# A change to a kernel

A Trainium2 kernel in Tile. Each change is traced through the code before it is run; then its result is given, and at the end why.

## The inputs

From the reference program:

~~~python
D_MODEL = 1024
BATCH = 1
SEQ = 256
DEPTH = 2
DEC_BATCH = 8
DEC_SEQ = 1
PAST_LEN = 256
PAGE_SIZE = 128
N_A_LAYERS = DEPTH // 2
N_B_LAYERS = DEPTH - N_A_LAYERS
S5_GROUP = 16
S5_GROUPS = D_MODEL // S5_GROUP
S5_STATE = 64
DT_MIN = 1e-3
DT_MAX = 1e-1
D_FF = 4 * D_MODEL
HEAD_DIM = 64
N_Q_HEADS = D_MODEL // HEAD_DIM
N_KV_HEADS = 4
Q_PER_KV = N_Q_HEADS // N_KV_HEADS
N_BRANCH = 3
CMP_BLOCK = 32
SEL_BLOCK = 64
N_SEL = 16
WINDOW = 512
CMP_HIDDEN = 4 * HEAD_DIM
Q_BLOCK = 64
ROPE_THETA = 10000.0
RMS_EPS = 1e-6
FORCE_SCORE = 1e3
kernel_name = 's5_nsa_yoco_decoder_step'
~~~

The reference program's inputs, by name, type and shape:

~~~text
x_prompt: float32 [1, 256, 1024]
x_sample: float32 [8, 1, 1024]
cache_cmp_kv: float32 [20, 128, 2, 4, 64]
cache_slc_kv: float32 [20, 128, 2, 4, 64]
cache_win_kv: float32 [8, 256, 2, 4, 64]
state_s5: float32 [1, 8, 64, 64, 2]
page_table: int32 [8, 2]
norm_mix: float32 [2, 1024]
norm_mlp: float32 [2, 1024]
w_up: float32 [2, 1024, 4096]
w_down: float32 [2, 4096, 1024]
s5_a_re: float32 [1, 64, 64]
s5_a_im: float32 [1, 64, 64]
s5_log_dt: float32 [1, 64]
s5_b_re: float32 [1, 64, 64, 16]
s5_b_im: float32 [1, 64, 64, 16]
s5_c_re: float32 [1, 64, 16, 64]
s5_c_im: float32 [1, 64, 16, 64]
s5_d: float32 [1, 1024]
s5_w_glu: float32 [1, 1024, 2048]
kv_norm: float32 [1024]
w_kv: float32 [1024, 1536]
k_norm: float32 [3, 64]
cmp_pos: float32 [2, 32, 64]
cmp_w1: float32 [2, 2048, 256]
cmp_w2: float32 [2, 256, 64]
nsa_w_in: float32 [1, 1024, 1072]
q_norm: float32 [1, 64]
nsa_w_o: float32 [1, 1024, 1024]
~~~

## The kernel

This version passes the check below. Parts that the changes do not touch are left out, as marked.

~~~python
import math
from contextlib import ExitStack
import numpy as np
import concourse.bass as bass
import concourse.tile as tile
from concourse import mybir
from concourse.masks import make_identity
NEG = -1e30
def _rope_tab(pos):
    f = np.power(np.float32(10000.0), -np.arange(32, dtype=np.float32) / np.float32(32)).astype(np.float32)
    a = np.asarray(pos, np.float32)[:, None] * f[None]
    c, s = np.cos(a), np.sin(a)
    return np.concatenate([c, c], 1), np.concatenate([-s, s], 1)
def shape_constants():
    p = np.arange(128)
    d = {}
    d["mask4"] = (p[:, None] // 32 == np.arange(4)[None]) * 1.0
    d["tri"] = np.where(p[None, :] <= p[:, None], 0.0, NEG)
    d["bone"] = (p[:, None] // 64 == p[None, :] // 64) / 64.0
    rot = np.zeros((128, 128))
    for m in range(128):
        if m % 64 < 32:
# ... lines 23 to 30 left out
    d["cs256"] = np.stack([np.tile(c[0], 2), np.tile(np.abs(s[0]) * np.sign(s[0][63] if s[0][63] else 1), 2)], 1)
    d["cs256"][:, 1] = np.tile(np.concatenate([s[0][32:], s[0][32:]]), 2)
# ... lines 33 to 58 left out
def small_constants():
    p = np.arange(128)
    t = p % 64 // 16
    return np.concatenate([t[:, None] == t[None], p[:, None] == 16 * np.arange(4)[None],
                           p[:, None] % 16 == np.arange(16)[None],
                           (p // 16 % 2)[:, None] == np.arange(2)[None]], 1).astype(np.float32)
# ... lines 65 to 67 left out
AF = mybir.ActivationFunctionType
ALU = mybir.AluOpType
AX = mybir.AxisListType
PSUM = bass.MemoryType.PSUM
PI = math.pi
EPS = 1e-6
NT = 264
class Ctx:
    pass
def mult(eng, out, a, b):
    eng.tensor_tensor(out, a, b, ALU.mult)
EXPC = (0.4999999403953552, 0.16666419804096222, 0.04166772961616516, 0.008374846540391445, 0.0013859227765351534)
def exp_acc(nc, pool, out, x, shape):
    V = nc.vector
    t, k, r, q = (pool.tile(shape, F32, tag=f"ex{i}", name=f"ex{i}") for i in range(4))
    s2 = pool.tile(shape, I32, tag="ex4", name="ex4")
# ... lines 84 to 93 left out
def rsqrt_steps(nc, pool, out, v, shape, bufs=None):
    V = nc.vector
    y = pool.tile(shape, F32, tag="rs0", name="rs0", bufs=bufs)
    a = pool.tile(shape, F32, tag="rs1", name="rs1", bufs=bufs)
    s = pool.tile(shape, I32, tag="rs2", name="rs2", bufs=bufs)
# ... lines 99 to 109 left out
def rsqrt_bits(nc, pool, out, v, shape, bufs=None):
    for _ in rsqrt_steps(nc, pool, out, v, shape, bufs):
        pass
def together(a, b, nb=1):
    for _ in a:
        for _ in range(nb):
            next(b, None)
    for _ in b:
        pass
F = dict(n=2, o=7, q=4, r=5)
def s5_stage(K, filler):
    nc, A, O = K.nc, K.A, K.O
    ident, ps = K.ident, K.ps
    V, S, G = nc.vector, nc.scalar, nc.gpsimd
    p, sm, tp = K.s5p, K.s5s, K.s5t
    TT = V.tensor_tensor
    def e8(shape, name, dt=F32):
        return K.e8.tile(shape, dt, tag="e8", name=name)
    tl = sm.tile([128, 1], F32, name="tl")
    S.activation(tl, K.ones[:, 0:1], AF.Sin)
    al = sm.tile([128, 3, 32], F32, name="al")
    nc.sync.dma_start(al, A["s5_al"])
    K.ptab = sm.tile([1, 16], I32, name="ptab")
    nc.sync.dma_start(K.ptab, A["page_table"])
    Bl = p.tile([128, 2, 2, 16, 16], F32, name="Bl")
    gB = p.tile([128, 2, 16, 16], F32, name="gB")
    nc.scalar.dma_start(Bl, A["s5_b"])
    nc.scalar.dma_start(gB, A["s5_gain"])
    K.fs = fs = e8([128, 2336], "fs")
# ... lines 139 to 141 left out
    Cl = p.tile([128, 2, 2, 16, 16], F32, name="Cl")
    nc.scalar.dma_start(Cl, A["s5_c"])
    U = e8([128, 2, 8, 2, 73], "U")
# ... lines 145 to 153 left out
    Bb = p.tile([128, 2, 16, 32], F32, name="Bb")
    V.memset(Bb, 0.0)
    Fb = p.tile([128, 4, 2, 16, 32], F32, name="Fb")
    def zero(t, n):
        S.activation(t, K.ones[:, 0:1].to_broadcast([128, n]), AF.Copy, scale=0.0)
# ... lines 159 to 162 left out
    dt = sm.tile([128, 32], F32, name="dt")
    exp_acc(nc, sm, dt, al[:, 2], [128, 32])
    ad = sm.tile([128, 2, 32], F32, name="ad")
    TT(ad, al[:, 0:2], dt.unsqueeze(1).to_broadcast([128, 2, 32]), ALU.mult)
    ard, aid = ad[:, 0], ad[:, 1]
    kf = sm.tile([128, 32], F32, name="kf")
    MAGIC = 12582912.0
    V.tensor_scalar(kf, aid, 1.0 / (2 * PI), MAGIC, ALU.mult, ALU.add)
    V.tensor_scalar(kf, kf, MAGIC, None, ALU.subtract)
    rs = sm.tile([128, 2, 32], F32, name="rs")
# ... lines 173 to 179 left out
    PIF = 3.1415925
    V.tensor_scalar(r, r, PIF, -PIF, ALU.min, ALU.max)
    sc = sm.tile([128, 2, 32], F32, name="sc")
# ... lines 183 to 185 left out
    mag = sm.tile([128, 32], F32, name="mag")
    exp_acc(nc, sm, mag, ard, [128, 32])
    den = sm.tile([128, 32], F32, name="den")
    t0 = sm.tile([128, 32], F32, name="t0")
    t1 = sm.tile([128, 32], F32, name="t1")
    am1 = sm.tile([128, 32], F32, name="am1")
# ... lines 192 to 195 left out
    def table(n, name):
        return tuple(sm.tile([128, n, 2, 2, 16], F32, name=f"{name}{i}") for i in "xrq")
    def swapped(x):
        return x[:, :, :, ::-1]
    def as_mult(T, a, b, act=False):
        x, r_, q_ = (t[:, a:b].rearrange("p k h r s -> p (k h) r s") for t in T)
        n = 2 * (b - a)
        re = x[:, :, 0:1].to_broadcast([128, n, 2, 16])
        if act:
            S.activation(r_, re, AF.Copy)
            S.activation(q_[:, :, 0], x[:, :, 1], AF.Copy, scale=-1.0)
            S.activation(q_[:, :, 1], x[:, :, 1], AF.Copy)
        else:
            V.tensor_copy(r_, re)
            V.tensor_scalar(q_[:, :, 0], x[:, :, 1], -1.0, None, ALU.mult)
            V.tensor_copy(q_[:, :, 1], x[:, :, 1])
    def tmul(T, o, a, y, n):
        x, r_, q_ = T
        w = sm.tile([128, n, 2, 2, 16], F32, tag="tw", name="tw")
        TT(x[:, o:o + n], x[:, a:a + n], r_[:, y:y + 1].to_broadcast([128, n, 2, 2, 16]), ALU.mult)
        TT(w, swapped(x)[:, a:a + n], q_[:, y:y + 1].to_broadcast([128, n, 2, 2, 16]), ALU.mult)
        TT(x[:, o:o + n], x[:, o:o + n], w, ALU.add)
    PT = PX, PR, PQ = table(5, "p")
# ... lines 219 to 223 left out
    t2 = sm.tile([128, 32], F32, name="t2")
# ... lines 225 to 231 left out
    ZR = sm.tile([128, 2, 2, 16], F32, name="ZR")
    ZQ = sm.tile([128, 2, 2, 16], F32, name="ZQ")
# ... lines 234 to 246 left out
    CQ = sm.tile([128, 4, 2, 2, 16], F32, name="CQ")
# ... lines 248 to 252 left out
    def gain(h):
        TT(Bl[:, h], Bl[:, h], gB[:, h].unsqueeze(1).to_broadcast([128, 2, 16, 16]), ALU.mult)
    def big(shape):
        n = int(np.prod(shape[1:]))
        return tp.tile([128, 2048], F32, tag="big", name="big")[:, 0:n]
    def powers_in(h):
        E[h] = e8([128, 2, 16, 4, 16], f"E{h}")
        e3[h] = p.tile([128, 2, 16, 16], F32, tag="e3", name="e3")
# ... lines 261 to 272 left out
    def bbar_block(h):
        for b in range(2):
            hs = slice(64 * b, 64 * b + 64)
            S.activation(Bb[hs, :, :, 16 * b:16 * b + 16], e3[h][hs], AF.Copy)
    def transpose_in(h):
        ET[h] = e8([128, 8, 2, 128], f"ET{h}")
        ETf = ET[h].rearrange("p q r x -> p (q r) x")
        for i in range(0, 16, 4):
            pt = ps("tr")
            for j in range(4):
                q, ri = (i + j) // 2, (i + j) % 2
                nc.tensor.transpose(pt[:, 128 * j:128 * j + 128],
                                    E[h][:, ri, 2 * q:2 * q + 2].rearrange("p a t c -> p (a t c)"), ident)
            S.activation(ETf[:, i:i + 4], pt[:, 0:512].rearrange("p (n x) -> p n x", x=128), AF.Copy)
    St = K.e16.tile([128, 2, 32, 73], F32, tag="e16", name="St")
# ... lines 288 to 308 left out
    def powers_out(h):
        Fc[h] = e8([128, 4, 2, 16, 16], f"Fc{h}")
        sh = [128, 4, 2, 16, 16]
        kb = lambda x: x[:, 1:5, h].unsqueeze(4).to_broadcast(sh)
        TT(Fc[h], Cl[:, h].unsqueeze(1).to_broadcast(sh), kb(PR), ALU.mult)
        w = big(sh).rearrange("p (k r s c) -> p k r s c", k=4, r=2, c=16)
        TT(w, Cl[:, h, ::-1].unsqueeze(1).to_broadcast(sh), kb(PQ), ALU.mult)
        TT(Fc[h], Fc[h], w, ALU.add)
    def expand(h, a, n):
        for b in range(2):
            hs = slice(64 * b, 64 * b + 64)
            S.activation(Fb[hs, :, :, a:a + n, 16 * b:16 * b + 16].rearrange("p k r s c -> p (k r) s c"),
                         Fc[h][hs, :, :, a:a + n].rearrange("p k r s c -> p (k r) s c"), AF.Copy)
    Kb = [None, None]
    dgn = sm.tile([128, 8], F32, name="dgn")
    dsk = sm.tile([128, 8, 16], F32, name="dsk")
# ... lines 325 to 345 left out
    SX = sm.tile([128, 9, 3, 32], F32, name="sx")
    def scan_tables():
        hs2 = lambda t: t.rearrange("p (h s) -> p h s", h=2)
        V.tensor_copy(hs2(SX[:, 1, 1]), PX[:, 4, :, 0])
        V.tensor_copy(hs2(SX[:, 1, 2]), PQ[:, 4, :, 0])
        V.tensor_copy(hs2(SX[:, 1, 0]), PX[:, 4, :, 1])
        for o, n in ((2, 1), (3, 2), (5, 4)):
            x, y = SX[:, o:o + n, 1:3], o - 1
            w = sm.tile([128, 4, 2, 32], F32, tag="tw", name="sw")[:, 0:n]
            TT(x, SX[:, 1:1 + n, 1:3], SX[:, y:y + 1, 1:2].to_broadcast([128, n, 2, 32]), ALU.mult)
            TT(w, SX[:, 1:1 + n, 2:0:-1], SX[:, y:y + 1, 0:3:2].to_broadcast([128, n, 2, 32]), ALU.mult)
            TT(x, x, w, ALU.add)
            V.tensor_scalar(SX[:, o:o + n, 0], SX[:, o:o + n, 2], -1.0, None, ALU.mult)
    def step(dst, src, n, i):
        sh = [128, 2, 32, n]
        w = tp.tile([128, 2048], F32, tag="big", name="big")
        a, b_ = (w[:, 512 * i:512 * i + 512].rearrange("p (r s n) -> p r s n", r=2, n=8)[:, :, :, 0:n] for i in range(2))
        x, o = St[:, :, :, src:src + n], St[:, :, :, dst:dst + n]
        TT(a, x, SX[:, i, 1:2].to_broadcast([128, 2, 32]).unsqueeze(3).to_broadcast(sh), ALU.mult)
        TT(b_, x[:, ::-1], SX[:, i, 0:3:2].unsqueeze(3).to_broadcast(sh), ALU.mult)
        TT(o, o, a, ALU.add)
        TT(o, o, b_, ALU.add)
    def up():
        for i in range(1, 7):
            step(16 + 8 * i, 8 + 8 * i, 8, 1)
        step(9, 64, 7, 1)
    def carry():
        for s in range(1, 7):
            step(9 + s, 8 + s, 1, 8)
    def down(s0, n):
        sl = slice(s0, s0 + n)
        for r_ in (0, 1):
            for rev in (0, 1):
                w = big([128, n, 7, 7]).rearrange("p (s i x) -> p s i x", i=7, x=7)
                c = St[:, r_ ^ rev, sl, 9:16].unsqueeze(2).to_broadcast([128, n, 7, 7])
                m = SX[:, 1:8, 2 * r_ if rev else 1, sl].rearrange("p i s -> p s i").unsqueeze(3).to_broadcast([128, n, 7, 7])
                o = St[:, r_, sl, 16:72].rearrange("p s (i x) -> p s i x", x=8)[:, :, :, 1:8]
                TT(w, c, m, ALU.mult)
                TT(o, o, w, ALU.add)
    yh, yl = [None], [None]
    def conv(ft, py):
        for d in range(4):
            nc.tensor.matmul(py[:, 8 + 64 * d if d else 0:NT], Kb[ft // 4][:, ft % 4, d],
                             xh[:, ft, 8 if d else 0:NT - 64 * d], start=(d == 0), stop=False)
    def from_states(ft, py):
        for t in range(4):
            for ri in range(2):
                for qd in range(4):
                    sl = 4 * (ft % 4) + qd
                    c0 = 8 if t else 0
                    nc.tensor.matmul(py[32 * qd:32 * qd + 32, c0 + 64 * t:72 + 64 * t], Fb[:, t, ri, sl],
                                     St[:, ri, 16 * (ft // 4) + sl, c0:72], start=False, stop=(t == 3 and ri == 1))
        ge = tp.tile([128, NT], F32, tag="ge", name="ge", bufs=2)
        S.activation(ge, py[:, 0:NT], AF.Gelu_apprx_tanh)
        S.activation(yh[0][:, ft], ge, AF.Copy)
        return ge
# ... lines 402 to 405 left out
    vm = sm.tile([128, 73], F32, name="vm")
    V.tensor_reduce(vm, pm[:, 0:511].rearrange("p (k n) -> p n k", k=7), AX.X, ALU.add)
    V.tensor_scalar(vm, vm, 1.0 / 1024, EPS, ALU.mult, ALU.add)
    rB = sm.tile([128, 73], F32, name="rB")
    rsqrt_bits(nc, sm, rB, vm, [128, 73])
    def scaled(h):
        u = U[:, h].rearrange("p q b n -> p (q b) n")
        TT(u, u, rB.unsqueeze(1).to_broadcast([128, 16, 73]), ALU.mult)
# ... lines 414 to 422 left out
    rb = sm.tile([128, NT], F32, name="rb")
# ... lines 424 to 446 left out
    for ft in range(6):
# ... lines 448 to 450 left out
    for ft in (6, 7):
# ... lines 452 to 454 left out
    def rests(fts):
        for ft in fts:
            TT(yl[0][:, ft], ges[ft], yh[0][:, ft].bitcast(F32), ALU.subtract)
# ... lines 458 to 462 left out
        for ft in range(s0 // 4, (s0 + n) // 4):
# ... lines 464 to 472 left out
    def finals():
# ... lines 474 to 485 left out
        X = fs[:, 1536:1632].rearrange("p (k s) -> p k s", k=3)
# ... lines 487 to 491 left out
        V.tensor_scalar(fin[:, 1], fin[:, 1], -1.0, None, ALU.mult)
        nc.sync.dma_start(O["s5_prompt"], fs[:, 1888:1952])
        yield
    K.finals = finals()
    filler(1000)
    return yh[0], yl[0]
def wload(K, src):
    raw = K.wr.tile([128, 8, 128], F32, tag="raw", name="raw")
    K.nc.sync.dma_start(raw, src)
    return raw
def wsplit(K, raw, n=8, parts=None):
    nc = K.nc
    for c in range(0, n, 4):
        h = K.wh.tile([128, 4, 128], F32R, tag="wh", name="wh")
        l = K.wh.tile([128, 4, 128], F32R, tag="wl", name="wl")
        for cols, src in parts or [(slice(0, 128), raw)]:
            nc.scalar.activation(h[:, :, cols], src[:, c:c + 4], AF.Copy)
            nc.vector.tensor_tensor(l[:, :, cols], src[:, c:c + 4], h[:, :, cols].bitcast(F32), ALU.subtract)
        for k in range(4):
            yield c + k, h[:, k], l[:, k]
def mm3(nc, out, wh, wl, xh, xl, start, stop):
    nc.tensor.matmul(out, wh, xh, start=start, stop=False)
    nc.tensor.matmul(out, wh, xl, start=False, stop=False)
    nc.tensor.matmul(out, wl, xh, start=False, stop=stop)
def split_x(K, src, h, l, g=None):
    nc = K.nc
    if g is None:
        nc.scalar.activation(h, src, AF.Copy)
        nc.vector.tensor_tensor(l, src, h.bitcast(F32), ALU.subtract)
    else:
        nc.scalar.activation(h, src, AF.Copy, scale=g)
        nc.vector.scalar_tensor_tensor(l, src, g, h.bitcast(F32), ALU.mult, ALU.subtract)
class Norm:
    def __init__(self, K):
        self.K = K
        self.acc = K.act.tile([128, NT], F32, tag="nacc", name="nacc")
        self.n = 0
    def add(self, x):
        nc, K = self.K.nc, self.K
        if self.n == 0:
            nc.scalar.activation(self.acc, x, AF.Square)
        else:
            sq = K.tmp.tile([128, NT], F32, tag="t", name="sq")
            nc.scalar.activation(sq, x, AF.Square)
            nc.gpsimd.tensor_tensor(self.acc, self.acc, sq, ALU.add)
        self.n += 1
    def meansq(self):
        nc, K = self.K.nc, self.K
        pt = K.ps("tr")
        nc.tensor.matmul(pt[:, 0:NT], K.ones, self.acc, start=True, stop=True)
        v = K.act.tile([128, NT], F32, tag="nv", name="nv")
        nc.vector.tensor_scalar(v, pt[:, 0:NT], 1.0 / 1024, EPS, ALU.mult, ALU.add)
        return v
def glu(K, gh, gl, xp, x, on_tile):
    nc = K.nc
    wv = K.A["s5_w_glu"]
    for m in range(8):
        pts = []
        for i in (1, 0):
            raw = wload(K, wv[i, m])
            pt = K.ps("mm")
            pts.append(pt)
            for k, h, l in wsplit(K, raw):
                mm3(nc, pt[:, 0:NT], h, l, gh[:, k], gl[:, k], k == 0, k == 7)
            if i == 1:
                sg = K.tmp.tile([128, NT], F32, tag="t", name="sg")
                nc.scalar.activation(sg, pt[:, 0:NT], AF.Sigmoid)
        z = K.tmp.tile([128, NT], F32, tag="t", name="z")
# ... lines 560 to 565 left out
def mlp(K, layer, xh, xl, norm, x, on_tile, side):
    nc = K.nc
    wu, wd = K.A["w_up"][layer], K.A["w_down"][layer]
    hh = [K.hid.tile([128, 8, NT], F32R, tag=f"hh{i}", name=f"hh{i}") for i in range(4)]
    hl = [K.hid.tile([128, 8, NT], F32R, tag=f"hl{i}", name=f"hl{i}") for i in range(4)]
    for m in range(32):
        raw = wload(K, wu[m])
        pt = K.ps("mm")
        for k, h, l in wsplit(K, raw):
            mm3(nc, pt[:, 0:NT], h, l, xh[:, k], xl[:, k], k == 0, k == 7)
        r = K.tmp.tile([128, NT], F32, tag="t", name="r")
        nc.scalar.activation(r, pt[:, 0:NT], AF.Relu)
        a = K.tmp.tile([128, NT], F32, tag="t", name="a")
        nc.vector.tensor_tensor(a, r, r, ALU.mult)
        split_x(K, a, hh[m // 8][:, m % 8], hl[m // 8][:, m % 8])
        if m == 0:
            r2 = norm.meansq()
            nc.vector.reciprocal(r2, r2)
        side(m)
    for m in range(8):
        pt = K.ps("mm")
        for q in range(4):
            raw = wload(K, wd[m, q])
            for k, h, l in wsplit(K, raw):
                mm3(nc, pt[:, 0:NT], h, l, hh[q][:, k], hl[q][:, k],
                    q + k == 0, q == 3 and k == 7)
        z = K.tmp.tile([128, NT], F32, tag="t", name="z")
# ... lines 593 to 595 left out
NP = 'm'
PDP = ()
PDA = ()
CPA = (0,)
PO = 'po'
NEG = -1e30
NPOOL = 20
def e8(K, shape, name, dt=F32):
    return K.e8.tile(shape, dt, tag="e8", name=name)
def comp_loads(K):
    nc = K.nc
    c = K.cp
    K.w2 = c.tile([128, 4, 64], F32, name="w2")
    nc.sync.dma_start(K.w2, K.A["cmp_w2"].rearrange("(x p) e -> p x e", p=128))
    K.gk = c.tile([128, 4, 64], F32, name="gk")
    nc.sync.dma_start(K.gk.rearrange("p a d -> p (a d)"), K.A["gains"].broadcast_to((128, 256)))
def comp_setup(K):
    nc = K.nc
    c = K.cp
    nc.gpsimd.tensor_scalar(K.gk[:, 3], K.gk[:, 3], 0.125, None, ALU.mult)
    K.ccT = c.tile([128, 2, 64], F32, name="ccT")
    rope_tables(K, K.ccT[:, 0], K.ccT[:, 1], K.cst("ccC"), K.cst("ccS"), 0)
    K.bias = c.tile([128, 4], F32, name="cbias")
    K.vcs = c.tile([128, 2, 64], F32, name="vcs")
    K.kcT = c.tile([128, 2, 64], F32, name="kcT")
def rope_tables(K, T1, T2, c, s, gi):
    g = K.gk[:, gi]
    G = K.nc.gpsimd
    G.tensor_tensor(T1, c, g, ALU.mult)
    G.tensor_tensor(T2[:, 0:32], s[:, 0:32], g[:, 32:64], ALU.mult)
    G.tensor_tensor(T2[:, 32:64], s[:, 32:64], g[:, 0:32], ALU.mult)
def comp_norm(K, pool, out, src, n):
    nc, V = K.nc, K.nc.vector
    sq = pool.tile([n, 64], F32, tag="cn", name="csq", bufs=3)
    ss = pool.tile([n, 1], F32, tag="cs1", name="css", bufs=2)
    nc.scalar.activation(sq, src, AF.Square, accum_out=ss)
    V.tensor_scalar(ss, ss, 1.0 / 64, EPS, ALU.mult, ALU.add)
    ri = pool.tile([n, 1], F32, tag="cs1", name="cri", bufs=2)
    rsqrt_bits(nc, pool, ri, ss, [n, 1])
    y = pool.tile([n, 64], F32, tag="cn", name="cy", bufs=3)
    t = pool.tile([n, 64], F32, tag="cn", name="ct", bufs=3)
# ... lines 637 to 641 left out
def sample_compress(K):
    nc = K.nc
    S, V, G = nc.scalar, nc.vector, nc.gpsimd
    K.pages = [nc.sync.value_load(K.ptab[0:1, i:i + 1]) for i in range(16)]
    w1v = K.A["cmp_w1"]
    def load(s, hf):
        blk = K.fil.tile([128, 17, 8, 16], F32, tag="blk", name="blk", bufs=3)
        f = lambda t: t.rearrange("p l x -> p (l x)")
        for pg in range(16):
            nc.sync.dma_start(f(blk[:, pg]), K.A["cache_cmp"][s, hf, bass.ds(K.pages[pg], 1)].rearrange("o p x -> (o p) x"))
        nc.sync.dma_start(f(blk[:, 16]), K.A["cmp_pos"][s, hf])
        return blk
    def load_w(s, lc):
        w = K.wr.tile([128, 4, 256], F32, tag="raw", name="w1")
        nc.sync.dma_start(w, w1v[s][:, 4 * lc:4 * lc + 4])
        return w
    w = {(0, lc): load_w(0, lc) for lc in range(2)}
    blk = {(0, 0): load(0, 0)}
    yield
    blk[0, 1] = load(0, 1)
    for lc in (2, 3):
        w[0, lc] = load_w(0, lc)
    yield
    comp_loads(K)
    blk[1, 0] = load(1, 0)
    yield
    for s in range(2):
        pts = [K.ps("fl"), K.ps("fl")]
        for lc in range(4):
            for l in range(4):
                for hf in range(2):
                    ll = 4 * lc + l
                    nc.tensor.matmul(pts[hf][:, 0:272], w[s, lc][:, l, 128 * hf:128 * hf + 128], blk[s, lc // 2][:, :, ll % 8],
                                     start=(ll == 0), stop=(ll == 15))
                if l == 1:
                    yield
            if s == 0:
                w[1, lc] = load_w(1, lc)
            if s == 0 and lc == 1:
                blk[1, 1] = load(1, 1)
            yield
        if s == 0:
            comp_setup(K)
            K.chid = e8(K, [128, 2, 2, 256], "chid")
        for hf in range(2):
            bi = K.bias[:, 2 * s + hf:2 * s + hf + 1]
# ... lines 688 to 690 left out
def comp_tail(K):
    nc = K.nc
    for bh in range(2):
# ... lines 694 to 699 left out
        kc = K.ld.tile([128, 64], F32, tag="cn", name="kc", bufs=3)
# ... lines 701 to 707 left out
def sample_keys(K):
    nc = K.nc
    S, V, G = nc.scalar, nc.vector, nc.gpsimd
    yield from comp_tail(K)
    K.KTs = [e8(K, [128, 2, 2, 522], f"KTs{i}") for i in range(4)]
    for b in range(8):
        kt = K.KTs[b // 2][:, b % 2]
        G.tensor_copy(kt[:, :, 0:8], K.kcT[:, :, 8 * b:8 * b + 8])
        for pg in range(2):
            nc.sync.dma_start(kt[:, :, 8 + 128 * pg:136 + 128 * pg], K.A["slc_kT"][bass.ds(K.pages[2 * b + pg], 1)]
                              .rearrange("o p g t -> (o p) g t"))
        nc.sync.dma_start(kt[:, :, 265:521], K.A["win_kT"][b])
        yield
def attn_tables(K):
    nc = K.nc
    K.gvec = K.tb.tile([128, 4], F32, name="gvec")
    nc.scalar.dma_start(K.gvec, K.A["gain_cols"])
    nc.vector.tensor_scalar(K.gvec[:, 3:4], K.gvec[:, 3:4], 0.125, None, ALU.mult)
    K.triR = K.tb.tile([128, 128], F32R, name="triR")
    nc.vector.tensor_copy(K.triR, K.cst("tri"))
    K.identR = K.tb.tile([128, 128], F32R, name="identR")
    nc.vector.tensor_copy(K.identR, K.ident)
    K.T = {}
    for nm, gi in (("slc", 1), ("win", 2), ("q", 3)):
        t1, t2 = (K.tb.tile([128, 2, 64], F32, name=f"T{i}{nm}") for i in range(2))
# ... lines 733 to 735 left out
        K.T[nm] = (t1, t2)
def kv_setup(K):
    at = K.at
    K.sK = at.tile([128, 12, 8], F32, name="sK")
    K.KTp = at.tile([128, 2, 2, 256], F32, name="KTp")
    K.Vp = at.tile([128, 2, 2, 256], F32, name="Vp")
    K.vnew = at.tile([8, 2, 256], F32, name="vnew")
    K.Qbd = at.tile([128, 8, 2, 32], F32, name="Qbd")
    K.nc.gpsimd.memset(K.Qbd, 0.0)
    K.kv, K.done = {}, {}
def token_scales(K, norm):
    nc, V = K.nc, K.nc.vector
    at, ak = K.at, K.ak
# ... lines 749 to 753 left out
    vt = ak.tile([128, 3], F32, name="vt")
# ... lines 755 to 757 left out
    K.rt = at.tile([128, 3], F32, name="rt")
    rsqrt_bits(nc, ak, K.rt, vt, [128, 3])
    K.et = at.tile([128, 2], F32, name="et")
    V.tensor_scalar(K.et, vt[:, 0:2], EPS, None, ALU.mult)
    K.es = at.tile([128, 8], F32, name="es")
    V.tensor_scalar(K.es, vx[:, 0:8], EPS, None, ALU.mult)
    pr = K.ps("tr")
    for i, (n, o) in enumerate(((128, 8), (128, 136), (8, 0))):
        dg = ak.tile([128, 128], F32, tag="dg", name="dg", bufs=2)
        V.tensor_scalar(dg[0:n, 0:n], K.ident[0:n, 0:n], K.rt[0:n, i:i + 1], None, ALU.mult)
        nc.tensor.matmul(pr[:, o:o + n], K.ones[0:n], dg[0:n, 0:n], start=True, stop=True)
    K.rstd = at.tile([128, NT], F32, name="rstd")
    nc.scalar.activation(K.rstd, pr[:, 0:NT], AF.Copy)
def kv_dense(K, br, xh, xl, queue, side):
    nc = K.nc
    wv = K.A["w_kv"]
    kv = K.kv[br] = K.ak.tile([128, 4, NT], F32, tag="kv", name="kv", bufs=3)
    for j in range(4):
        raw = wload(K, wv[4 * br + j])
        pt = K.ps("mm")
        for k, h, l in wsplit(K, raw):
            mm3(nc, pt[:, 0:NT], h, l, xh[:, k], xl[:, k], k == 0, k == 7)
        nc.scalar.activation(kv[:, j], pt[:, 0:NT], AF.Copy)
        K.done[br] = j + 1
        if br > 0 and j == 1:
            queue.append(kv_post(K, br))
        side()
def kv_scale(K):
    kv = K.kv[0]
    K.nc.vector.tensor_tensor(kv, kv, K.rstd.unsqueeze(1).to_broadcast([128, 4, NT]), ALU.mult)
def token_major(K, tag, tiles):
    pt = K.ps(tag)
    for qt in range(2):
        for j in range(2):
            o = 256 * qt + 128 * j
            K.nc.tensor.transpose(pt[:, o:o + 128], tiles[:, j, 8 + 128 * qt:136 + 128 * qt], K.ident)
    return pt.rearrange("p (q x) -> p q x", q=2)
def feature_major(K, tag, out, src):
    pt = K.ps(tag)
    for j in range(2):
        for qt in range(2):
            o = 256 * j + 128 * qt
            K.nc.tensor.transpose(pt[:, o:o + 128], src[:, qt, 128 * j:128 * j + 128], K.ident)
    K.nc.scalar.activation(out, pt.rearrange("p (j t) -> p j t", j=2), AF.Copy)
def kv_post(K, br):
    nc = K.nc
    S, V, G = nc.scalar, nc.vector, nc.gpsimd
    kv, nm = K.kv[br], ("cmp", "slc", "win")[br]
    if br == 0:
        nc.sync.dma_start(K.O["cmp_kv"], kv)
        yield
        return
    tm = K.ak.tile([128, 2, 512], F32, tag="tmk", name="tm", bufs=2)
# ... lines 811 to 820 left out
    G.tensor_copy(K.Vp[:, :, br - 1], tm[:, :, 256:512])
    nc.sync.dma_start(K.O[f"{nm}_kv_prompt"].rearrange("(q p) x -> p q x", q=2), tm)
    yield
    ps8 = K.ps("tr")
# ... lines 825 to 828 left out
def norm_rope(K, out, src, T):
    nc = K.nc
    S, V, G = nc.scalar, nc.vector, nc.gpsimd
    aq = K.aq
    h4 = lambda t: t.rearrange("p q (h d) -> p q h d", d=64)
    ss = aq.tile([128, 2, 4], F32, tag="tss", name="ss", bufs=3)
    t = aq.tile([128, 2, 256], F32, tag="tsq", name="t", bufs=2)
# ... lines 836 to 844 left out
    ri = aq.tile([128, 2, 4], F32, tag="tri", name="ri", bufs=3)
    rsqrt_bits(nc, aq, ri, ss, [128, 2, 4], 3)
    (G if "m" in NP else V).tensor_tensor(h4(out), h4(out), ri.unsqueeze(3).to_broadcast([128, 2, 4, 64]), ALU.mult)
def prompt_blocks(K, kv, s):
    nc = K.nc
    for gp in range(2):
        for g2 in range(2):
            for l in range(2):
                src = kv[64 * g2:64 * g2 + 64, 2 * s + gp, 8:NT].rearrange("p (n t l) -> p l n t", n=8, l=2)[:, l]
                dst = K.blkP[64 * l:64 * l + 64, s].rearrange("p t (n g) -> p g n t", g=4)[:, 2 * gp + g2]
                if l == 0:
                    nc.scalar.activation(dst, src, AF.Copy)
                else:
                    nc.vector.tensor_copy(dst, src)
def compress_weights(K):
    w1v = K.A["cmp_w1"]
    K.w1p = [e8(K, [128, 2, 4, 256], f"w1p{i}") for i in range(2)]
    for lc in range(4):
        K.nc.sync.dma_start(K.w1p[lc // 2][:, lc % 2], w1v[0][:, 4 * lc:4 * lc + 4])
def prompt_compress(K):
    nc = K.nc
    S, V, G = nc.scalar, nc.vector, nc.gpsimd
    at, ak = K.at, K.ak
    w1v = K.A["cmp_w1"]
    hid = ak.tile([128, 2, 2, 32], F32, name="hidP")
    K.blkP = ak.tile([128, 2, 16, 32], F32, tag="QT", name="blkP", bufs=1)
    for s in range(2):
        prompt_blocks(K, K.kv[0], s)
        if s == 1:
            yield
        pt = K.ps(PO)
        for lc in range(4):
            if s == 0:
                w = K.w1p[lc // 2][:, lc % 2]
            else:
                w = K.wr.tile([128, 4, 256], F32, tag="raw", name="w1")
                nc.sync.dma_start(w, w1v[s][:, 4 * lc:4 * lc + 4])
            for l in range(4):
                nc.tensor.matmul(pt[32 * l:32 * l + 32, 0:256], K.blkP[:, s, 4 * lc + l], w[:, l],
                                 start=(lc == 0), stop=(lc == 3))
            yield
        part = ak.tile([128, 256], F32, tag="part", name="part", bufs=1)
        S.activation(part, pt[:, 0:256], AF.Copy)
        ph = K.ps(PO)
        for hf in range(2):
            nc.tensor.matmul(ph[:, 32 * hf:32 * hf + 32], part[:, 128 * hf:128 * hf + 128], K.cst("selq"),
                             start=True, stop=True)
            S.activation(hid[:, s, hf], ph[:, 32 * hf:32 * hf + 32], AF.Gelu_apprx_tanh,
                         bias=K.bias[:, 2 * s + hf:2 * s + hf + 1])
    yield
    pc = K.ps(PO)
    for s in range(2):
        for hf in range(2):
            nc.tensor.matmul(pc[0:32, 64 * s:64 * s + 64], hid[:, s, hf], K.w2[:, 2 * s + hf],
                             start=(hf == 0), stop=(hf == 1))
    vc = ak.tile([32, 64], F32, name="vcp")
    V.tensor_copy(vc, pc[0:32, 64:128])
    kc = ak.tile([32, 64], F32, tag="cn", name="kcp", bufs=3)
    comp_norm(K, ak, kc, pc[0:32, 0:64], 32)
    yield
    K.kcb = at.tile([128, 2, 16], F32, name="kcb")
    G.memset(K.kcb, 0.0)
    pk = K.ps(PO)
    nc.tensor.transpose(pk[0:64, 0:32], kc, K.ident[0:32, 0:32])
    for g in range(4):
        S.activation(K.kcb[64 * (g % 2):64 * (g % 2) + 64, g // 2, 8 * (g % 2):8 * (g % 2) + 8],
                     pk[0:64, 0:32].rearrange("d (x g) -> d g x", g=4)[:, g], AF.Copy)
    pr = K.ps(PO)
    for gp in range(2):
        nc.tensor.matmul(pr[0:64, 64 * gp:64 * gp + 64], K.cst("selrep")[0:32, 64 * gp:64 * gp + 64], vc,
                         start=True, stop=True)
    K.vcm = at.tile([64, 2, 8, 64], F32, name="vcm")
    for gp in range(2):
        V.tensor_tensor(K.vcm[:, gp], pr[0:64, 64 * gp:64 * gp + 64].unsqueeze(1).to_broadcast([64, 8, 64]),
                        K.cst("mcv")[0:64].unsqueeze(2).to_broadcast([64, 8, 64]), ALU.mult)
    yield
def gates(K, xh, xl):
    nc = K.nc
    S, V, G = nc.scalar, nc.vector, nc.gpsimd
    at, ak = K.at, K.ak
    raw = K.wr.tile([128, 8, 48], F32, tag="raw", name="wg")
    nc.sync.dma_start(raw, K.A["w_gate"])
    pt = K.ps("mm")
    for k, h, l in wsplit(K, raw, parts=[(slice(0, 48), raw)]):
        mm3(nc, pt[0:48, 0:NT], h[:, 0:48], l[:, 0:48], xh[:, k], xl[:, k], k == 0, k == 7)
    g = ak.tile([48, NT], F32, name="gT")
    V.tensor_tensor(g, pt[0:48, 0:NT], K.rstd[0:48], ALU.mult)
    S.activation(g, g, AF.Sigmoid)
    S.activation(ak.tile([1, 1], F32, name="tle"), g[0:1, 0:1], AF.Exp)
    K.gp = at.tile([128, 2, 16, 3], F32, name="gp")
# ... lines 935 to 938 left out
    K.gs = at.tile([128, 2, 3], F32, name="gs")
    pg = K.ps("tr")
    for bh in range(2):
        lt = ak.tile([48, 4, 32], F32, tag="pct", name="glt", bufs=1)
# ... lines 943 to 947 left out
def q_dense(K, xh, xl, gp, queue):
    nc = K.nc
    S, V, G = nc.scalar, nc.vector, nc.gpsimd
    wv = K.A["w_q"][gp]
    for rp in range(2):
        for r in range(2):
            raw = wload(K, wv[2 * rp + r])
            pt = K.ps("mm")
            for k, h, l in wsplit(K, raw):
                mm3(nc, pt[:, 0:NT], h, l, xh[:, k], xl[:, k], k == 0, k == 7)
            S.activation(K.qr[gp][:, 2 * rp + r], pt[:, 0:NT], AF.Copy)
            if r == 1:
                G.tensor_copy(K.sK[:, 4 + 4 * gp + 2 * rp:6 + 4 * gp + 2 * rp], K.qr[gp][:, 2 * rp:2 * rp + 2, 0:8])
                queue.append(q_post(K, gp, rp))
            yield
def q_post(K, gp, rp):
    tag = "mm" if gp else "tr"
    r = slice(2 * rp, 2 * rp + 2)
    y = K.aq.tile([128, 2, 256], F32, tag="qn", name="qn", bufs=2)
    norm_rope(K, y, token_major(K, tag, K.qr[gp][:, r]), K.T["q"])
    yield
    feature_major(K, tag, K.QT[:, 4 * gp + 2 * rp:4 * gp + 2 * rp + 2], y)
    yield
def prompt_attn(K, oh, ol, side):
    nc = K.nc
    S, V, G = nc.scalar, nc.vector, nc.gpsimd
    aa = K.aa
    pcts = {}
    def cmp_branch(gp):
        cS = aa.tile([128, 2, 8, 8], F32, tag="cS", name="cS", bufs=1)
# ... lines 978 to 986 left out
        m = aa.tile([128, 2, 8], F32, tag="cm", name="cm", bufs=2)
# ... lines 988 to 991 left out
        dn = aa.tile([128, 2, 8], F32, tag="cd", name="cd", bufs=2)
# ... lines 993 to 1003 left out
        pcts[gp] = aa.tile([64, 256], F32, tag="pct", name="pct", bufs=2)
# ... lines 1005 to 1024 left out
    def softmax(gp, rp, u, banks):
        n = 4 if u == 0 else 2
        L = 512 // n
        out = []
        for g2 in range(2):
            head = (2 * gp + g2) * 4 + 2 * rp + max(u - 1, 0)
            sv = banks[g2].rearrange("p (n k) -> p n k", n=n)
            nm = aa.tile([128, n], F32, tag="nm", name="nm", bufs=6)
            den = aa.tile([128, n], F32, tag="den", name="den", bufs=6)
            P = aa.tile([128, 522], F32, tag="P", name="P", bufs=4)[:, 0:512].rearrange("p (n k) -> p n k", n=n)
# ... lines 1035 to 1044 left out
            else:
                (G if (u > 0, g2) in PDP else V).tensor_tensor(P, P, den.unsqueeze(2).to_broadcast([128, n, L]), ALU.mult)
            out.append(P)
        return out
    def transposed(gp, rp, u, Ps, PTs):
# ... lines 1050 to 1064 left out
    def values(gp, r, PT):
        po = K.ps(PO)
        nc.tensor.matmul(po[:, 0:256], K.vcm[:, gp, 2 * r:2 * r + 2].rearrange("p a d -> p (a d)"), pcts[gp],
                         start=True, stop=False)
        for br in range(2):
            for kt in range(2):
                for g2 in range(2):
                    g = 2 * gp + g2
                    rhs = PT[:, g2, br, 0:256] if kt == 0 else PT[:, g2, br, 256:384]
                    nc.tensor.matmul(po[64 * g2:64 * g2 + 64, 128 * kt:256], K.Vp[:, kt, br, 64 * g:64 * g + 64], rhs,
                                     start=False, stop=(br == 1 and kt == 1))
        split_x(K, po[:, 0:256], oh[:, 4 * gp + r, 8:NT], ol[:, 4 * gp + r, 8:NT])
    units = [(gp, rp, u) for gp in range(2) for rp in range(2) for u in range(3)]
    sc, sm = {}, {}
    n = len(units)
    cmp_branch(0)
    for i in range(n + 2):
# ... lines 1082 to 1085 left out
        if i >= 2:
            gp, rp, u = units[i - 2]
            if u == 0:
                PTs = [aa.tile([128, 2, 2, 384], F32, tag="PT", name="PT", bufs=3) for _ in range(2)]
# ... lines 1090 to 1093 left out
def rsqrt_pool(nc, pool, out, v, shape):
    G = nc.gpsimd
    y = pool.tile(shape, F32, tag="rs0", name="rs0")
    a = pool.tile(shape, F32, tag="rs1", name="rs1")
    s = pool.tile(shape, I32, tag="rs2", name="rs2")
    nc.vector.tensor_scalar(s, v.bitcast(I32), 1, None, ALU.logical_shift_right)
    nc.vector.tensor_scalar(y.bitcast(I32), s, -1.0, float(0x5F3759DF), ALU.mult, ALU.add)
    for i in range(3):
        G.tensor_tensor(a, y, y, ALU.mult)
        G.tensor_tensor(a, a, v, ALU.mult)
        G.tensor_scalar(a, a, -0.5, 1.5, ALU.mult, ALU.add)
        G.tensor_tensor(out if i == 2 else y, a, y, ALU.mult)
def sample_qk(K):
    nc = K.nc
    S, V, G = nc.scalar, nc.vector, nc.gpsimd
    at, ak = K.at, K.aa
    f = lambda t: t.rearrange("p a b -> p (a b)")
    sq = ak.tile([128, 12, 8], F32, name="ssq")
# ... lines 1112 to 1114 left out
    v = ak.tile([128, 4, 8, 4], F32, tag="pe", name="sv", bufs=1).rearrange("p a b c -> p (a b c)")[:, 0:96]
    V.tensor_tensor(v.rearrange("p (a b) -> p a b", b=8), pt[:, 0:96].rearrange("p (a b) -> p a b", b=8),
                    K.es.unsqueeze(1).to_broadcast([128, 12, 8]), ALU.add)
    ri = ak.tile([128, 96], F32, name="sri")
# ... lines 1119 to 1127 left out
    sR = at.tile([128, 12, 8], F32, name="sR")
# ... lines 1129 to 1131 left out
    for i in range(4):
        for br in range(2):
            G.tensor_copy(K.KTs[i][:, :, :, 264 + 257 * br].rearrange("p b g -> p g b"),
                          sR[:, 2 * br:2 * br + 2, 2 * i:2 * i + 2])
    nc.sync.dma_start(K.O["new_k"], sR[:, 0:4])
    nc.sync.dma_start(K.O["new_v"], K.vnew)
    for gp in range(2):
        for g2 in range(2):
# ... lines 1140 to 1142 left out
def load_values(K, bh):
    nc = K.nc
    t = [e8(K, [128, 4, 2, 256], f"vr{bh}{br}") for br in range(bh == 0, 2)]
    if bh == 0:
        t = [K.vr0.rearrange("p k n -> p (k n)")[:, 0:2048].rearrange("p (b g x) -> p b g x", b=4, g=2)] + t
    for b4 in range(4):
        b = 4 * bh + b4
        for pg in range(2):
            nc.sync.dma_start(t[0][:, b4, pg], K.A["slc_v"][bass.ds(K.pages[2 * b + pg], 1)]
                              .rearrange("o t x -> (o t) x"))
        nc.sync.dma_start(t[1][:, b4], K.A["cache_win_kv"][b, :, 256:512].rearrange("(g t) x -> t g x", t=128))
    return t
def sample_attn(K, oh, ol):
    nc = K.nc
    S, V, G = nc.scalar, nc.vector, nc.gpsimd
    aa = K.aa
    os = aa.tile([128, 8, 8], F32, name="os")
    vr = {0: load_values(K, 0)}
    for bh in range(2):
# ... lines 1162 to 1171 left out
        P = aa.tile([128, 522], F32, tag="sP", name="sP", bufs=1)
        m = aa.tile([128, 3], F32, tag="sm", name="sm", bufs=2)
        den = aa.tile([128, 3], F32, tag="sden", name="sden", bufs=2)
# ... lines 1175 to 1184 left out
        pe = aa.tile([128, 4, 8, 4], F32, tag="pe", name="pe", bufs=1)
# ... lines 1186 to 1188 left out
        pn = aa.tile([128, 2, 8], F32, tag="pn", name="pn", bufs=1)
# ... lines 1190 to 1195 left out
        pts = [K.tmp.tile([128, NT], F32, tag="t", name="pts") for _ in range(2)]
# ... lines 1197 to 1203 left out
        ptx = aa.tile([128, 3, 128], F32, tag="ptx", name="ptx", bufs=1)
# ... lines 1205 to 1217 left out
        t = K.tmp.tile([128, NT], F32, tag="t", name="so")[:, 0:256].rearrange("p (g d) -> p g d", g=4)
        V.tensor_tensor(t, po[:, 0:256].rearrange("p (g d) -> p g d", g=4),
                        K.cst("maskg").unsqueeze(2).to_broadcast([128, 4, 64]), ALU.mult)
        o = aa.tile([128, 64], F32, tag="so2", name="so2", bufs=1)
# ... lines 1222 to 1231 left out
        yield
    split_x(K, os, oh[:, :, 0:8], ol[:, :, 0:8])
def out_proj(K, oh, ol, x, split, on_tile):
    nc = K.nc
    wv = K.A["nsa_w_o"]
    def part(m, gps):
        n = 4 * len(gps)
        raw = K.wr.tile([128, n, 128], F32, tag="raw", name="raw")
        nc.sync.dma_start(raw, wv[m][:, 4 * gps[0]:4 * gps[0] + n])
        pt = K.ps("mm")
        for k, h, l in wsplit(K, raw, n):
            kk = 4 * gps[0] + k
            mm3(nc, pt[:, 0:NT], h, l, oh[:, kk], ol[:, kk], k == 0, k == n - 1)
        nc.vector.tensor_tensor(x[:, m], x[:, m], pt[:, 0:NT], ALU.add)
        if gps[-1] == 1:
            on_tile(m)
# ... lines 1248 to 1251 left out
def one(f, *a):
    f(*a)
    yield
def build(ctx, tc, A, O):
    nc = tc.nc
    K = Ctx()
    K.nc, K.tc, K.A, K.O = nc, tc, A, O
    _, off = shape_constants()
    cp = K.cp = ctx.enter_context(tc.tile_pool(name="cp", bufs=1))
    phase = ExitStack()
    pools = {}
    def psum(ctx, name, bufs):
        pool = ctx.enter_context(tc.tile_pool(name=name, bufs=1, space=PSUM))
        for tag in bufs:
            pools[tag] = pool, bufs[tag], tag
    K.ps = lambda tag: pools[tag][0].tile([128, 512], F32, tag=pools[tag][2], name="ps_" + tag, bufs=pools[tag][1])
# ... lines 1268 to 1270 left out
    ctile = cp.tile([128, wid], F32, name="cst")
    K.cst = lambda n: ctile[:, off[n][0]:off[n][1]]
    K.ident, K.mask4 = cp.tile([128, 128], F32, name="ident"), K.cst("mask4")
    make_identity(nc, K.ident)
    K.ones = cp.tile([128, 128], F32, name="ones")
    nc.vector.memset(K.ones, 1.0)
    K.vec = cp.tile([128, 198], F32, name="vec")
    K.e8 = ctx.enter_context(tc.tile_pool(name="e8", bufs=E8N))
    K.e16 = ctx.enter_context(tc.tile_pool(name="e16", bufs=1))
    def pair(a, b, dt):
        t = K.e16.tile([128, 2, 2336], dt, tag="e16", name=a + b)
        return [t[:, i, 0:2112].rearrange("p (k n) -> p k n", n=NT) for i in range(2)]
    K.wr = ctx.enter_context(tc.tile_pool(name="wr", bufs=4))
    K.load_cst = lambda: nc.sync.dma_start(ctile, A["cst"])
    ft = lambda dt, name: e8(K, [128, 8, NT], name, dt)
    K.wh = ctx.enter_context(tc.tile_pool(name="wh", bufs=4))
    with ExitStack() as es:
        K.fil = es.enter_context(tc.tile_pool(name="fil", bufs=1))
        K.s5p = es.enter_context(tc.tile_pool(name="s5", bufs=1))
        K.s5s = es.enter_context(tc.tile_pool(name="s5s", bufs=1))
        K.s5t = es.enter_context(tc.tile_pool(name="s5t", bufs=1))
        es.enter_context(tc.manual_schedule())
        steps = sample_compress(K)
        def filler(n):
            for _ in range(n):
                next(steps, None)
        gh, gl = s5_stage(K, filler)
    K.act = ctx.enter_context(tc.tile_pool(name="act", bufs=1))
    K.tmp = ctx.enter_context(tc.tile_pool(name="tmp", bufs=6))
    K.tb = ctx.enter_context(tc.tile_pool(name="tb", bufs=1))
    x = ft(F32, "x")
    xh, xl = pair("xh", "xl", F32R)
    n1 = Norm(K)
    def on1(m):
        split_x(K, x[:, m], xh[:, m], xl[:, m], K.vec[:, 16 + m:17 + m])
        n1.add(x[:, m])
        if m > 0:
            with after(nc.vector):
                next(K.finals, None)
    def after(eng):
        return tc.issue_after([i for i in nc.cur_bb.bb.instructions if i.engine == eng.engine][-1])
    with tc.issue_after(K.last_scan):
        glu(K, gh, gl, K.xp, x, on1)
    with ExitStack() as es:
        K.hid = es.enter_context(tc.tile_pool(name="hid", bufs=1))
        kh, kl = pair("kh", "kl", F32R)
        n2 = Norm(K)
        def on2(m):
            split_x(K, x[:, m], kh[:, m], kl[:, m], K.vec[:, 32 + m:33 + m])
            n2.add(x[:, m])
            if m == 1:
                compress_weights(K)
            with after(nc.sync):
                nc.sync.dma_start(O["win_old"][m], A["cache_win_kv"][m, 1:256])
        K.ld = es.enter_context(tc.tile_pool(name="ld", bufs=2))
        keys = sample_keys(K)
        def side(m):
            if m < 4 or m % 2 == 0:
                next(keys, None)
            if m == 10:
                with after(nc.gpsimd), after(nc.vector):
                    attn_tables(K)
# ... lines 1333 to 1336 left out
    with ExitStack() as es:
        K.at = es.enter_context(tc.tile_pool(name="at", bufs=1))
        K.aq = es.enter_context(tc.tile_pool(name="aq", bufs=1))
        K.QT = K.at.tile([128, 8, 256], F32, name="QT")
        with ExitStack() as ek:
            K.ak = ek.enter_context(tc.tile_pool(name="ak", bufs=1))
            kv_setup(K)
            queue, comp, qs = [], [], []
            def steps_of(plan):
                it = iter(plan)
                def step():
                    while queue and next(queue[0], "end") == "end":
                        queue.pop(0)
                    for c in next(it, ""):
                        next((comp if c == "c" else qs)[0], None)
                return step
            def split_q():
                K.qh, K.ql = ft(F32R, "qh"), ft(F32R, "ql")
                for m in range(8):
                    split_x(K, x[:, m], K.qh[:, m], K.ql[:, m], K.vec[:, 8 + m:9 + m])
                    yield
            qs.append(split_q())
            def step_0():
                if not K.kv.get("scales"):
                    K.kv["scales"] = True
                    token_scales(K, n2)
            kv_dense(K, 0, kh, kl, queue, step_0)
            kv_scale(K)
            queue.append(kv_post(K, 0))
            comp.append(prompt_compress(K))
            step = steps_of(PLAN)
            kv_dense(K, 1, kh, kl, queue, step)
            K.qr = {0: K.ak.tile([128, 4, NT], F32, tag="kv", name="qr0", bufs=3)}
            def do_kv2():
                kv_dense(K, 2, kh, kl, queue, step)
            def do_q0():
                for _ in q_dense(K, K.qh, K.ql, 0, queue):
                    step()
            for f in (do_kv2, do_q0) if KVQ else (do_q0, do_kv2):
                f()
            gates(K, K.qh, K.ql)
            step()
            qr1, K.vr0 = pair("qr1", "vr0", F32)
            K.qr[1] = qr1[:, 0:4]
            queue1 = []
            q1 = q_dense(K, K.qh, K.ql, 1, queue1)
            for i in range(Q1):
                next(q1)
                step()
            while queue:
                step()
            for _ in comp[0]:
                pass
        oh, ol = ft(F32R, "oh"), ft(F32R, "ol")
        with ExitStack() as ek:
            K.aa = ek.enter_context(tc.tile_pool(name="aa", bufs=1))
            steps = {"s": one(sample_qk, K), "a": sample_attn(K, oh, ol)}
            def side(i, cmp_branch):
                steps.setdefault("d", one(cmp_branch, 1))
                for c in SIDE.get(i, ""):
                    if c == "q":
                        with after(nc.tensor):
                            next(q1, None)
                    else:
                        next(steps[c] if c in steps else queue1[int(c)], None)
            prompt_attn(K, oh, ol, side)
            for _ in q1:
                pass
            for g in queue1 + [steps[c] for c in "dsa"]:
                for _ in g:
                    pass
        yh, yl = ft(F32R, "yh"), ft(F32R, "yl")
        n3 = Norm(K)
        def on3(m):
            split_x(K, x[:, m], yh[:, m], yl[:, m], K.vec[:, 24 + m:25 + m])
            n3.add(x[:, m])
        out_proj(K, oh, ol, x, SPLIT, on3)
    with ExitStack() as es:
        K.hid = es.enter_context(tc.tile_pool(name="hid", bufs=1))
        def on4(m):
            nc.sync.dma_start(O["y"][m], x[:, m])
        mlp(K, 1, yh, yl, n3, x, on4, lambda m: None)
E8N = 7
PSC = dict(fl=2, tr=3)
PSA = dict(mm=3)
PSB = dict(sc=2,po=1)
SIDE = {0: "0", 1: "q0", 2: "1s", 3: "1", 4: "ad", 5: "aa", 6: "aa", 7: "aa", 8: "aa", 9: "aa", 10: "a"}
Q1 = 3
KVQ = 0
PLAN = ('cccc', 'qqq', 'qqq', 'qq', '', 'c', 'c', 'c', 'c', 'c', '', 'c', 'c', 'c', 'c', 'c')
SPLIT = 3
_OUTS = (("y", (8, 128, 264)), ("cmp_kv", (128, 4, 264)), ("slc_kv_prompt", (256, 512)), ("win_kv_prompt", (256, 512)),
         ("win_old", (8, 255, 512)), ("new_k", (128, 4, 8)), ("new_v", (8, 2, 256)),
         ("s5_prompt", (128, 64)), ("s5_sample", (128, 512)))
def tiles(w, k=8):
    K_, M = w.shape
    return w.reshape(K_ // (128 * k), k, 128, M // 128, 128).transpose(3, 0, 2, 1, 4)
def inputs_of(x):
# ... lines 1435 to 1454 left out
    return dict(
# ... lines 1456 to 1471 left out
        cmp_pos=np.repeat(pos[..., None], 16, -1).reshape(2, 2, 128, 128),
        cmp_w1=x["cmp_w1"].reshape(2, 16, 128, 256).transpose(0, 2, 1, 3),
        cmp_w2=x["cmp_w2"].reshape(512, 64), cst=shape_constants()[0])
def outputs_of(r):
# ... lines 1476 to 1487 left out
def kernel(**inputs):
# ... lines 1489 to 1492 left out
    ins, A, O = {}, {}, {}
    for n, a in arr.items():
        a = np.ascontiguousarray(a)
        ins[n + "_in"] = a
        A[n] = nc.dram_tensor(n + "_in", a.shape, mybir.dt.from_np(a.dtype), kind="ExternalInput").ap()
    for n, s in _OUTS:
        O[n] = nc.dram_tensor(n + "_out", s, F32, kind="ExternalOutput").ap()
# ... lines 1500 to 1505 left out
~~~

## The check

Each version is built for the chip and then run in the instruction-level simulator with its race detector on. The run must end, and the outputs must be finite and agree with the reference within bounds. A version can fail by a data race, a semaphore race, a deadlock, NaN or inf, wrong values, a read of memory that it has not written, or a refusal by the build. The simulator fills memory that was never written with NaN and refuses most reads of bytes that still belong to an earlier tile. Tile gives a tile its slot at its first write; tiles of one tag take their slots in the order in which the code first writes them, while other ready work may be reordered; a deadlock over slots is found when the kernel is built. The race detector takes semaphore waits and drains, with what follows from them, as order. Queue order serves between TensorE's matmuls and transposes, except in the row-tile case below; on another engine it does not order a compute instruction's write after an earlier compute instruction's read, whatever the distance. It also counts as data races, when nothing orders them, two engines on one PSUM bank and 32-partition quadrant, reads included; two matmuls from different row tiles of one tiling mode into one bank and quadrant; and two Pool instructions in which different Q7 cores both read or both write the same 16 partitions, the cores being counted from each operand's start partition. A wait on an engine's compute instruction covers its earlier compute instructions. Most reads of SBUF or PSUM bytes last written under another tensor's name are refused, padding included.

## Change 1, to the kernel above

~~~diff
--- before.py
+++ after.py
@@ -856,11 +856,6 @@
                     nc.scalar.activation(dst, src, AF.Copy)
                 else:
                     nc.vector.tensor_copy(dst, src)
-def compress_weights(K):
-    w1v = K.A["cmp_w1"]
-    K.w1p = [e8(K, [128, 2, 4, 256], f"w1p{i}") for i in range(2)]
-    for lc in range(4):
-        K.nc.sync.dma_start(K.w1p[lc // 2][:, lc % 2], w1v[0][:, 4 * lc:4 * lc + 4])
 def prompt_compress(K):
     nc = K.nc
     S, V, G = nc.scalar, nc.vector, nc.gpsimd
@@ -874,11 +869,8 @@
             yield
         pt = K.ps(PO)
         for lc in range(4):
-            if s == 0:
-                w = K.w1p[lc // 2][:, lc % 2]
-            else:
-                w = K.wr.tile([128, 4, 256], F32, tag="raw", name="w1")
-                nc.sync.dma_start(w, w1v[s][:, 4 * lc:4 * lc + 4])
+            w = K.wr.tile([128, 4, 256], F32, tag="raw", name="w1")
+            nc.sync.dma_start(w, w1v[s][:, 4 * lc:4 * lc + 4])
             for l in range(4):
                 nc.tensor.matmul(pt[32 * l:32 * l + 32, 0:256], K.blkP[:, s, 4 * lc + l], w[:, l],
                                  start=(lc == 0), stop=(lc == 3))
@@ -1315,11 +1307,11 @@
         K.hid = es.enter_context(tc.tile_pool(name="hid", bufs=1))
         kh, kl = pair("kh", "kl", F32R)
         n2 = Norm(K)
+        K.qh, K.ql = ft(F32R, "qh"), ft(F32R, "ql")
         def on2(m):
             split_x(K, x[:, m], kh[:, m], kl[:, m], K.vec[:, 32 + m:33 + m])
             n2.add(x[:, m])
-            if m == 1:
-                compress_weights(K)
+            split_x(K, x[:, m], K.qh[:, m], K.ql[:, m], K.vec[:, 8 + m:9 + m])
             with after(nc.sync):
                 nc.sync.dma_start(O["win_old"][m], A["cache_win_kv"][m, 1:256])
         K.ld = es.enter_context(tc.tile_pool(name="ld", bufs=2))
@@ -1341,21 +1333,15 @@
         with ExitStack() as ek:
             K.ak = ek.enter_context(tc.tile_pool(name="ak", bufs=1))
             kv_setup(K)
-            queue, comp, qs = [], [], []
+            queue, comp = [], []
             def steps_of(plan):
                 it = iter(plan)
                 def step():
                     while queue and next(queue[0], "end") == "end":
                         queue.pop(0)
-                    for c in next(it, ""):
-                        next((comp if c == "c" else qs)[0], None)
+                    for _ in range(next(it, 0)):
+                        next(comp[0], None)
                 return step
-            def split_q():
-                K.qh, K.ql = ft(F32R, "qh"), ft(F32R, "ql")
-                for m in range(8):
-                    split_x(K, x[:, m], K.qh[:, m], K.ql[:, m], K.vec[:, 8 + m:9 + m])
-                    yield
-            qs.append(split_q())
             def step_0():
                 if not K.kv.get("scales"):
                     K.kv["scales"] = True
@@ -1423,7 +1409,7 @@
 SIDE = {0: "0", 1: "q0", 2: "1s", 3: "1", 4: "ad", 5: "aa", 6: "aa", 7: "aa", 8: "aa", 9: "aa", 10: "a"}
 Q1 = 3
 KVQ = 0
-PLAN = ('cccc', 'qqq', 'qqq', 'qq', '', 'c', 'c', 'c', 'c', 'c', '', 'c', 'c', 'c', 'c', 'c')
+PLAN = (0,) + 14 * (1,)
 SPLIT = 3
 _OUTS = (("y", (8, 128, 264)), ("cmp_kv", (128, 4, 264)), ("slc_kv_prompt", (256, 512)), ("win_kv_prompt", (256, 512)),
          ("win_old", (8, 255, 512)), ("new_k", (128, 4, 8)), ("new_v", (8, 2, 256)),
~~~

### Trace

Step 1. The hunks, in order.
- `compress_weights` is removed: e8 tiles `w1p0`, `w1p1` and four DMAs from `w1v[0]`.
- `prompt_compress`: for both s, `w` is now a `K.wr` tile, tag `raw`, [128,4,256], with its own DMA.
- Before the first MLP: `K.qh, K.ql = ft(F32R, ...)`, e8 tag, [128,8,264]. `on2` gains a `split_x` into column m of them and loses the m == 1 call.
- `steps_of`: integer counts advance `comp[0]`; `qs` and `split_q` are gone.
- `PLAN` becomes `(0,)` plus fourteen 1s.

Step 2. Removed names. Does anything still read `K.w1p` or `qs`? In the printed lines `K.w1p` was read only in `prompt_compress`, at the line now replaced, and `compress_weights` was called only in `on2`. `qs` was read only inside `step`. Lines 1333-1336 are left out and not guessed at. `K.qh` is read by `q_dense` and `gates`; it is set before the MLP, so the attribute exists.

Step 3. Values of `qh`, `ql`. Is x[:, m] final when `on2(m)` runs? The lines of `mlp` after `z` are left out, but `on2` itself does `split_x(K, x[:, m], kh[:, m], ...)` and `n2.add(x[:, m])` from that column. x is next changed in `out_proj`, by `V.tensor_tensor(x[:, m], x[:, m], pt...)`. The old `split_q` thus read the same column with the same `K.vec[:, 8 + m:9 + m]`. With m from 0 to 7, all 8 x 264 columns of both tiles are written before `q_dense` reads `xh[:, k]`, k from 0 to 7.

Step 4. Operands of the added split. ScalarE writes F32R h from SBUF x with a [128,1] scale; VectorE runs `scalar_tensor_tensor` on x, g and `h.bitcast(F32)`, all in SBUF at partition 0. These shapes and dtypes equal the `kh`/`kl` split one line above. VectorE reads h after ScalarE wrote it, a tracked dependency. There is no start-quadrant difference, which the Trainium skill names as the hazard for two SBUF inputs.

Step 5. e8 slots, E8N = 7. `ft` makes no claim; the first write does. During the up part, `side` advances `keys` at m = 0..3 and at 4, 6, ..., 30: 4 + 14 = 18 advances. `sample_keys` has 8 yields of its own, plus those of `comp_tail`, whose body is partly left out but loops over only two bh values. KTs0 to KTs3 are thus traced in the up part as far as the visible counts show, before the down part calls `on2(0)`.
Holders then: x and four KTs, five slots. gh and gl end with `glu`; chid ends in the compression tail; fs ends with the `finals` steps, which `on1` advances. Two slots remain, and `qh`, `ql` take them at `on2(0)`: 7 of 7. Formerly `w1p0`, `w1p1` took the same two at `on2(1)`.
Could an eighth tile be wanted while qh and ql live? The next e8 first writes are oh, ol and the value tiles in the attention phase. Formerly that phase began with x, KTs, qh, ql as well. The last reader of qh is `q1`, advanced at side index 1 ("q0"), ahead of the first `values` call, which comes at i ≥ 2 with u > 0. Later pressure does not change, and the w1p to qh handover has vanished.

Step 6. Slot size and padding. qh needs 2112 floats against fs's 2336 in the same tag, so a slot does not grow. No read of qh leaves its 2112 floats.

Step 7. The raw ring, four slots. Does `prompt_compress` hold a raw tile across a yield? For each lc: tile, DMA, four matmuls, then `yield`. All readers of `w` are traced before the next `wload`. First trip: step 1 falls after j = 1 of `kv_dense(1)`, whose raw has been consumed by `wsplit`; comp's `w` claims a slot and its readers depend only on `blkP` and `pt`. Middle trip, lc 2: same form. Last, lc 3: `stop` set, then `yield`. No raw claim depends on a later raw claim, so no cycle forms. Size: 4 x 256 = 8 x 128 = 1024 floats.
Weights: s = 0 now loads `w1v[0][:, 4*lc:4*lc+4]`, and `w[:, l]` is row block 4*lc + l, the block that `K.w1p[lc // 2][:, lc % 2]` gave.

Step 8. Plan timing against tag `kv`, bufs 3. First writes: kv0, kv1, qr0 (KVQ = 0 runs `do_q0` first), then kv2, which needs one of those three released. Who reads kv0 late? `prompt_blocks(K, K.kv[0], 1)`. Advances: step 0 none; steps 1, 2, 3 in `kv_dense(1)` give lc 0, 1, 2; step 4, the first of q0, gives lc 3; step 5 runs `part`, `ph`, hid and `prompt_blocks(..., 1)`, stopping at the s == 1 yield. Steps 6 and 7 finish q0. `kv_dense(2)` follows, so kv0's last comp reader is traced before kv2's first write. `kv_post(0)` issues its DMA at step 0. The old plan also reached `prompt_blocks(1)` at step 5. No cycle.

Step 9. The count of advances. `prompt_compress` yields 4 + 1 + 4 + 1 + 1 + 1 = 12 times. Steps run 4 + 4 + 4 + 1 + 3 = 16, of which 14 advance comp; `next(comp[0], None)` absorbs the surplus, and `for _ in comp[0]` drains any rest. `comp.append` precedes `steps_of(PLAN)`, so `comp[0]` exists; `next(it, 0)` gives 0 beyond the end, and `while queue` still drains because each step advances the queue.

Step 10. PSUM tag `po`, one buffer. Only `prompt_compress` uses it in these steps: pt, ph, pt, ph, pc, pk, pr, each consumed by a traced reader before the next first write. Shifting the first use from step 0 to step 1 adds no second holder. The matmuls still write `pt[32 * l:32 * l + 32]` as column tiles of full-K operands, so no row-tile clash arises.

Step 11. Neighbours and waits. The removed DMAs carried only Tile's own semaphores, regenerated with the program. `after(nc.sync)` in `on2` takes the last sync instruction in the block; `wload` DMAs on sync stand before it at every m, so the list is not empty. Other `ak` tags used by comp (`cn`, `part`, `hidP`) keep their internal order; `kv_post` is partly left out and takes its visible tile from `tmk`.

Step 12. Weighing. No fault met. The riskiest new access is the first write of qh and ql at `on2(0)` with five e8 slots held; `keys` advancing through `if m < 4 or m % 2 == 0` in the up part, and the removal of w1p from the same two slots, close it. The forecast is a pass, with the left-out lines as the remaining doubt.

Verdict before the run: it passes the check (chance of passing: 90 in 100).

### Result

The version passed the check. It also gave the right result on a Trainium2 chip.

## Why change 1 passed

A near version deadlocked:

~~~text
DeadlockException: Deadlock detected!
Tile qr1vr0_5687 (needed by I-6185, InstDMACopy from kernel.py::1151) is waiting for a slot of tag 'e16' of pool 'e16' (bufs=1); all of that tag's slots are held by khkl_2034.
Tile w1p0_3802 (needed by I-3804, InstDMACopy from kernel.py::863) is waiting for a slot of tag 'e8' of pool 'e8' (bufs=7); all of that tag's slots are held by KTs0_2253, KTs1_2254, KTs2_2255, KTs3_2256, qh_2036, ql_2037, x_1370.
Tile raw_5502 (needed by I-5503, InstDMACopy from kernel.py::500) is waiting for a slot of tag 'raw' (without tag= or offset=, a tile's tag is its name) of pool 'wr' (bufs=4); all of that tag's slots are held by w1_5297, w1_5372, w1_5421, w1_5496.
[cut]
~~~

From that version to this one:

~~~diff
--- before.py
+++ after.py
@@ -857,9 +857,4 @@
                 else:
                     nc.vector.tensor_copy(dst, src)
-def compress_weights(K):
-    w1v = K.A["cmp_w1"]
-    K.w1p = [e8(K, [128, 2, 4, 256], f"w1p{i}") for i in range(2)]
-    for lc in range(4):
-        K.nc.sync.dma_start(K.w1p[lc // 2][:, lc % 2], w1v[0][:, 4 * lc:4 * lc + 4])
 def prompt_compress(K):
     nc = K.nc
@@ -875,9 +870,6 @@
         pt = K.ps(PO)
         for lc in range(4):
-            if s == 0:
-                w = K.w1p[lc // 2][:, lc % 2]
-            else:
-                w = K.wr.tile([128, 4, 256], F32, tag="raw", name="w1")
-                nc.sync.dma_start(w, w1v[s][:, 4 * lc:4 * lc + 4])
+            w = K.wr.tile([128, 4, 256], F32, tag="raw", name="w1")
+            nc.sync.dma_start(w, w1v[s][:, 4 * lc:4 * lc + 4])
             for l in range(4):
                 nc.tensor.matmul(pt[32 * l:32 * l + 32, 0:256], K.blkP[:, s, 4 * lc + l], w[:, l],
@@ -1321,6 +1313,4 @@
             n2.add(x[:, m])
             split_x(K, x[:, m], K.qh[:, m], K.ql[:, m], K.vec[:, 8 + m:9 + m])
-            if m == 1:
-                compress_weights(K)
             with after(nc.sync):
                 nc.sync.dma_start(O["win_old"][m], A["cache_win_kv"][m, 1:256])
@@ -1420,5 +1410,5 @@
 Q1 = 3
 KVQ = 0
-PLAN = (4, 0, 0, 0, 0, 1, 1, 1, 1, 1, 0, 1, 1, 1, 1, 1)
+PLAN = (0,) + 14 * (1,)
 SPLIT = 3
 _OUTS = (("y", (8, 128, 264)), ("cmp_kv", (128, 4, 264)), ("slc_kv_prompt", (256, 512)), ("win_kv_prompt", (256, 512)),
~~~

The risky place is the `e8` tag with `E8N = 7`. During the first MLP's down part, `x` and `KTs0` to `KTs3` hold five slots. `on2(0)` first writes `qh` and `ql`, filling seven. They stay until the last `q1` work in the attention phase.

The near version also split `qh`, `ql` in `on2`, but kept `if m == 1: compress_weights(K)`. Its message says exactly that: `w1p0_3802` waits while `KTs0` to `KTs3`, `qh`, `ql` and `x` hold all seven slots. None can leave first. `w1p` feeds the s = 0 matmuls of `prompt_compress`, and the s = 1 `w1` tiles fill the `raw` ring (four `w1` in the message); later weight loads, which `qh`'s readers need, wait behind them. The order of this chain is likely, since the message is cut. `qr1vr0` waiting for `khkl` looks like a consequence.

This version drops `compress_weights` and gives s = 0 its own `K.wr` tile per `lc`, so no eighth `e8` tile is wanted there. Each `w` is read by its four matmuls before the `yield`, and these matmuls wait for no `e8` slot, so the `raw` slot comes back. `PLAN` changes as well, which moves the first four advances of `prompt_compress` to later steps; it adds no `e8` tile. The rule on slots (first write takes one; a build-time deadlock) is stated under "The check"; the count is from the code and the message.

The trace in hindsight. Step 5 decided it: seven of seven slots at `on2(0)`, with the w1p pair gone. The near version's holder list confirms its names and its count. Step 7 closed the other half, the `raw` ring.

Two small false statements. Step 2: "`qs` was read only inside `step`"; `qs.append(split_q())` used it too, also removed. Step 4: the `kh`/`kl` split stands two lines above, with `n2.add` between, not one. The other counts hold: 18 advances, 12 yields, 16 steps with 14 advances.

Step 5's release of fs, chid, gh and gl, and its timing of `values`, rest on left-out lines; step 3 says that the `mlp` lines after `z` are left out and infers from `on2` that the column is final. The pass settles that the build finds no slot cycle and the values agree; the message settles which seven tiles hold the slots in the down part.

To carry over. When a change moves the first write of long-lived tiles earlier, list every holder of their tag at that moment, and check that any tile still to be written under that tag which those holders' last readers need, directly or through another tag's slots, can get a slot before those readers.
